# A change to a kernel

A Trainium2 kernel in raw Bass. Each change is traced through the code before it is run; then its result is given, and at the end why.

## The inputs

From the reference program:

~~~python
D_MODEL = 1024
BATCH = 1
SEQ = 512
DEPTH = 1
CHUNK = 64
MIX_WIDTH = D_MODEL
LRU_WIDTH = MIX_WIDTH // 2
ATT_WIDTH = MIX_WIDTH - LRU_WIDTH
LRU_BLOCKS = 8
LRU_BLOCK_W = LRU_WIDTH // LRU_BLOCKS
CONV_W = 4
LRU_C = 8.0
ATT_HEADS = 8
ATT_HEAD_DIM = ATT_WIDTH // ATT_HEADS
Q_BLOCK = 128
D_FF = -(-8 * D_MODEL // (3 * 256)) * 256
IN_COLS = 2 * LRU_WIDTH + 3 * ATT_WIDTH
EPS = 1e-6
CONV_WIDTH = D_MODEL // 2
CONV_GROUPS = 8
CONV_K = 3
ATTN_HEADS = 8
HEAD_DIM = 64
ATTN_WIDTH = ATTN_HEADS * HEAD_DIM
N_BRANCH = 2
FFN_HIDDEN = 2816
FFN_CONV_K = 3
IN_SPLITS = (CONV_WIDTH, CONV_WIDTH, CONV_WIDTH, ATTN_WIDTH, ATTN_WIDTH, ATTN_WIDTH, ATTN_HEADS, N_BRANCH * D_MODEL)
IN_WIDTH = sum(IN_SPLITS)
_drawn_inputs = setup_inputs
def setup_inputs(seed=0):
    out = dict(first_inputs(seed))
    for name, value in second_inputs(seed + 1).items():
        if name != "x":
            out[name + "_2"] = value
    return out
def setup_inputs(seed=0):
    import zlib
    import numpy as np
    out = dict(_drawn_inputs(seed))
    spreads = {}
    factors = {'b_rg': 8.0,
     'b_ig': 8.0,
     'norm_mix_g_2': 2.859,
     'b_gate_2': 8.0,
     'norm_ffn_g_2': 12.461,
     'norm_f_g_2': 7.704}
    for name, (base, spread) in spreads.items():
        noise = np.random.default_rng([zlib.crc32(name.encode()), seed]).standard_normal(out[name].shape)
        drawn = base * np.exp(spread * noise) if base else spread * noise
        out[name] = __import__('jax').numpy.asarray(drawn.astype(out[name].dtype))
    for name, factor in factors.items():
        out[name] = (out[name] * factor).astype(out[name].dtype)
    return out
~~~

## The kernel

This version passes the check below. Parts that the changes do not touch are left out, as marked.

~~~python
from contextlib import ExitStack
import concourse.bass as bass
from concourse import mybir
F32 = mybir.dt.float32
F32R = mybir.dt.float32r
BF16 = mybir.dt.bfloat16
ALU = mybir.AluOpType
ACT = mybir.ActivationFunctionType
P = 128
TOKENS = 512
D = 1024
DC = D // P
TB = TOKENS // P
WIDTH = 512
WC = WIDTH // P
HEADS = 8
HD = WIDTH // HEADS
# ... lines 18 to 20 left out
SCALE = HD ** -0.5
# ... lines 22 to 24 left out
ROWS_B = SLAB // WIDTH
FFN_STEPS = FF // COLS_A
CAUSAL = sum(TOKENS - P * b for b in range(TB))
HALF = TOKENS // 2
# ... lines 29 to 32 left out
ROWS = [("norm_mix", 8), ("norm_ffn", 8), ("norm_final", 8), ("conv_w", 16), ("conv_b", 4), ("b_rg", 4),
        ("b_ig", 4), ("lru_lambda", 4), ("norm_lru_out", 4), ("norm_att_out", 4), ("norm_mix_g_2", 8),
# ... lines 35 to 82 left out
S_K = _cols_a("w_in", 3 * WIDTH, WIDTH)
S_V = _add("w_in", "B", 0, ROWS_B, 4 * WIDTH, WIDTH)
# ... lines 85 to 94 left out
F_AT = 6 * WIDTH
# ... lines 96 to 106 left out
S_GA = _cols_a("w_in_2", F_AT + HEADS + D, D)
# ... lines 108 to 117 left out
GROUP = []
_g = -1
for _s in range(N_SLABS):
    _inner = (_s in (S_V + 1, S_V2 + 1)
# ... lines 122 to 135 left out
def _shares_count(g):
    s = GROUP.index(g)
    return s < S_LG or S_Q <= s < S_FFN or S_K2 <= s < S_GC or S_OC2 <= s < S_GA or S_OA2 <= s < S_O2
EVICTED_BEFORE = [sum(_shares_count(k) for k in range(g)) for g in range(GROUP[-1] + 1)]
def freed(g):
    s = GROUP.index(g)
    if S_LG <= s < S_Q:
        return "lg_ready", 2 * (s - S_LG + 1)
    if S_FFN <= s < S_DOWN:
        return ("ffn_up" if (s - S_FFN) % 2 else "ffn_gate"), 2 * ((s - S_FFN) // 2 + 1)
    if S_DOWN <= s < S_K2:
        return "src_ready", src_count(C_MIX2 + (WC if s == S_DOWN else 2 * WC) - 1)
    if S_GC <= s < S_OC2:
        return "gate_pre", 2 * (s - S_GC + 1)
    if S_GA <= s < S_OA2:
        return "gate_pre", DC + 2 * (s - S_GA + 1)
    if S_O2 <= s < S_UP:
        return "src_ready", src_count(C_UP2 + 2 * (s - S_O2) + 1)
    if S_UP <= s < S_DOWN2:
        return "up_scaled", 2 * (s - S_UP + 1)
# ... lines 156 to 161 stand in the diff
SQ_DONE = [8, 12, 16, 24, 39, 40, 48]
RSTD_AT = [0, 1, 2, 0, 1, 2, 0]
TURN = [0, 1, 2, 3, 5, 4, 6]
def two_blocks(nc, t, out):
    with ExitStack() as ctx:
        def sb(name, shape, dt=F32, where=None):
            return (where or ctx).enter_context(nc.sbuf_tensor(name, shape, dt))
        def sem(name):
            return ctx.enter_context(nc.semaphore(name))
        xT = sb("xT", [P, DC, TOKENS])
        raw = sb("raw", [P, 2, SLAB])
        w_hi = sb("w_hi", [P, 2, SLAB], F32R)
        w_lo = sb("w_lo", [P, 2, SLAB], F32R)
# ... lines 175 to 194 left out
        act_hi = sb("act_hi", [P, DC, TOKENS], F32R, act_scope)
        act_lo = sb("act_lo", [P, DC, TOKENS], F32R, act_scope)
        scope = ExitStack()
        hid_hi = sb("hid_hi", [P, FC, TOKENS], F32R, scope)
        hid_lo = sb("hid_lo", [P, FC, TOKENS], F32R, scope)
        scope.close()
        hid = sb("hid", [P, FC, TOKENS], F32, scope)
        part_hi = sb("part_hi", [P, 3, 4 * HALF], F32R, scope)
        part_lo = sb("part_lo", [P, 3, 4 * HALF], F32R, scope)
        x_buf = [sb("x_buf0", [P, SLAB], F32, scope), sb("x_buf1", [P, SLAB], F32, scope),
# ... lines 205 to 207 left out
                 nc.alloc_sbuf_tensor_at("y_buf2", [P, 3 * WIDTH], F32, offset=act_base + 4 * 3 * WIDTH)]
        scope.close()
        lx = sb("lx", [P, WC, TOKENS], F32, scope)
        inner = ExitStack()
        soft_hi = sb("soft_hi", [P, 2, CAUSAL], F32R, inner)
        inner.close()
        lg = sb("lg", [P, WC, TOKENS], F32, scope)
        xc = sb("xc", [P, WC, TOKENS], F32, scope)
        xin = sb("xin", [P, TB, D], F32, inner)
        first_rows = sb("first_rows", [FIRST_ROWS, P], F32, inner)
        rows = sb("rows", [NROWS - FIRST_ROWS, P], F32, inner)
        tap_rows = sb("tap_rows", [TAP_ROWS, 2, P], F32, inner)
        inner.close()
# ... lines 221 to 227 stand in the diff
        root_t = sb("root_t", [P, 2, TOKENS], F32, inner)
        lru_rc = sb("lru_rc", [P, TOKENS], F32, inner)
        lru_a = sb("lru_a", [P, TOKENS], F32, inner)
        inner.close()
        stick = sb("stick", [P, 2, CAUSAL], F32, inner)
        soft = sb("soft", [P, 2, CAUSAL], F32, inner)
        att = sb("att", [P, 2, CAUSAL], F32, inner)
        inner.close()
        sb("stick_place", [P, 2, CAUSAL], F32, inner)
        soft_lo = sb("soft_lo", [P, 2, CAUSAL], F32R, inner)
        inner.close()
        scope.close()
        m_hi = sb("m_hi", [P, DC, TOKENS], F32R, inner)
        inner.close()
        q2 = sb("q2", [P, WC, TOKENS], F32, scope)
        k2 = sb("k2", [P, WC, TOKENS], F32, scope)
        v2 = sb("v2", [P, TB, WIDTH], F32, scope)
        gc = sb("gc", [P, DC, TOKENS], F32, scope)
        fsum = sb("fsum", [HEADS, 2, TOKENS], F32, inner)
        f_split = sb("f_split", [HEADS, 2, TOKENS], F32R, inner)
        inner.close()
        ga = sb("ga", [P, DC, TOKENS], F32, scope)
        m_lo = sb("m_lo", [P, DC, TOKENS], F32R, inner)
        inner.close()
        neg_f = sb("neg_f", [P, HEADS, TOKENS], F32, scope)
        conv_p = sb("conv_p", [P, WC, TOKENS], F32, inner)
        conv_u = sb("conv_u", [P, WC, TOKENS], F32, inner)
        inner.close()
        z_hi = sb("z_hi", [P, WC, TOKENS], F32R, inner)
# ... lines 257 to 262 stand in the diff
        act_scope.close()
        xnat = sb("xnat", [P, TB, D], F32, act_scope)
        gain_out = sb("gain_out", [P, D], F32, act_scope)
        junk = sb("junk", [P, WIDTH], F32, act_scope)
        act_scope.close()
        psum = ctx.enter_context(nc.psum_tensor("psum", [P, 8, TOKENS], F32))
        x_in = [sem(f"x_in{b}") for b in range(TB)]
        first_in, row_in = sem("first_in"), sem("row_in")
        bd_in, gain_in = sem("bd_in"), sem("gain_in")
        raw_in = [sem("raw_in0"), sem("raw_in1")]
        x_chain = [sem(f"x_chain{j}") for j in range(3)]
        y_chain = [sem(f"y_chain{j}") for j in range(3)]
        x_added = [sem(f"x_added{j}") for j in range(3)]
        y_added = [sem(f"y_added{j}") for j in range(3)]
# ... lines 277 to 285 left out
        slab_done = sem("slab_done")
        evicted = sem("evicted")
        src_ready = sem("src_ready")
        act_hi_ready, act_lo_ready = sem("act_hi_ready"), sem("act_lo_ready")
        sq_ready, sq_summed = sem("sq_ready"), sem("sq_summed")
        ssq_done, root_done, rstd_ready = sem("ssq_done"), sem("root_done"), sem("rstd_ready")
        dve_step = sem("dve_step")
        act_step = sem("act_step")
        conv_done, gates_done, gate_read, tanh_done = sem("conv_done"), sem("gates_done"), sem("gate_read"), sem("tanh_done")
        root_t_done, gelu_done = sem("root_t_done"), sem("gelu_done")
        row_turned = sem("row_turned")
        lg_ready = sem("lg_ready")
        lru_scaled = sem("lru_scaled")
        v_half, v_read = sem("v_half"), sem("v_read")
        early_done, early_read = sem("early_done"), sem("early_read")
        z_done, z_abs, z_log, soft_ready = sem("z_done"), sem("z_abs"), sem("z_log"), sem("soft_ready")
        soft_hi_ready, soft_lo_ready = sem("soft_hi_ready"), sem("soft_lo_ready")
        suffix_done, att_ready, pv_done = sem("suffix_done"), sem("att_ready"), sem("pv_done")
        ffn_gate, ffn_silu = sem("ffn_gate"), sem("ffn_silu")
        ffn_up, ffn_hidden = sem("ffn_up"), sem("ffn_hidden")
        hid_hi_ready, hid_lo_ready = sem("hid_hi_ready"), sem("hid_lo_ready")
        sum_made, part_hi_ready, part_lo_ready = sem("sum_made"), sem("part_hi_ready"), sem("part_lo_ready")
# ... lines 308 to 313 stand in the diff
        gate_pre, gate_ready = sem("gate_pre"), sem("gate_ready")
        s_done, s_max, p_exp, p_ready2, pt_done, pt_ready = sem("s_done"), sem("s_max"), sem("p_exp"), sem("p_ready2"), sem("pt_done"), sem("pt_ready")
        pv2_done = sem("pv2_done")
        up_scaled, up_tap, up_conv, up_silu = sem("up_scaled"), sem("up_tap"), sem("up_conv"), sem("up_silu")
        up_mid = sem("up_mid")
        up_hidden, up_hi, up_lo = sem("up_hidden"), sem("up_hi"), sem("up_lo")
        rows_done, xn_gained, xn_scaled = sem("rows_done"), sem("xn_gained"), sem("xn_scaled")
        xn_inverse = sem("xn_inverse")
        xn_turned, xn_ready, xn_sum, xn_root, xn_out, stored = sem("xn_turned"), sem("xn_ready"), sem("xn_sum"), sem("xn_root"), sem("xn_out"), sem("stored")
        def col(name, j, n=P):
            return par[0:n, AT[name] + j:AT[name] + j + 1]
        def tap_col(tap, chunk):
            return par[:, bass.ds(chunk + (NROWS + tap * 2 * FC), 1)]
# ... lines 327 to 347 left out
        def _(sp):
            def load_slab(s, i=None):
# ... lines 350 to 356 left out
                dst = home(s, nk * nc_).rearrange("p (k n) -> p k n", k=nk)
                sp.dma_start(dst, src).then_inc(landed(s)[0], 16)
# ... lines 359 to 386 left out
            for s in range(S_DOWN, S_K2):
# ... lines 388 to 390 left out
                if s == S_DOWN + 2:
                    sp.wait_ge(slab_done, S_DOWN)
# ... lines 393 to 398 left out
            for s in range(S_DOWN2, N_SLABS):
                load_slab(s)
                if s == S_DOWN2 + 2:
                    sp.wait_ge(slab_done, S_DOWN2)
# ... lines 403 to 410 left out
        def _(pool):
# ... lines 412 to 446 left out
            for rs in ((N_MIX,), (N_LRU,), (N_ATT,), (N_FFN,), (N_FINAL, N_MIX2), (N_FFN2,)):
                if rs[0] == N_FINAL:
                    for s in range(S_DOWN, S_K2):
                        add_block(s)
                for c in range(4 if rs[0] in (N_LRU, N_ATT) else DC):
                    for r in rs:
                        pool.wait_ge(sq_ready, n + 1)
                        if c == 0:
                            if r >= 2:
                                pool.wait_ge(ssq_done, r - 1)
                            ins = g.tensor_copy(acc[:, r % 2], sq[:, n % 2])
                        else:
                            pool.wait_ge(sq_summed, n)
# ... lines 460 to 465 stand in the diff
                    g.memset(gate_bd[:], 0.0).then_inc(bd_zeroed, 1)
        @block.scalar
        def _(act):
            A = nc.scalar.activation
            state = {"sq": 0}
            def split_w(s, i=None, last=False):
                if s >= N_SLABS:
                    return
                step = 0 if i is None else i
                n = SLABS[s][3] * SLABS[s][5] if i is None else SLAB
                act.wait_ge(*landed(s, step))
                if s >= 2:
                    act.wait_ge(slab_done, s - 1 + step * 2)
                A(w_hi[:, s % 2, 0:n], home(s, n), ACT.Copy).then_inc(w_hi_ready, 1)
            def square(src, scale=1.0):
                n = state["sq"]
                if n >= 2:
                    act.wait_ge(sq_summed, n - 1)
                A(sq[:, n % 2], src, ACT.Square, scale=scale).then_inc(sq_ready, 1)
                state["sq"] += 1
            def split_act(q, hi, src, gain, free=None):
                act.wait_ge(src_ready, src_count(q))
                if free is not None:
                    act.wait_ge(slab_done, free)
                A(hi, src, ACT.Copy, scale=gain).then_inc(act_hi_ready, 1)
            def root(r, src):
                act.wait_ge(ssq_done, r + 1)
                A(rstd[:, RSTD_AT[r]], src, ACT.Sqrt, bias=eps[:, 0:1],
                  scale=1.0 / (WIDTH if r in (N_LRU, N_ATT) else D)).then_inc(root_done, 1)
# ... lines 495 to 499 left out
            for c in range(DC):
                split_act(C_MIX + c, act_hi[:, c], xT[:, c], col("norm_mix", c))
                square(xT[:, c])
# ... lines 503 to 510 left out
            for s in range(0, S_V + 1):
                if s == S_V:
                    root(N_LRU, psum[:, 6])
# ... lines 514 to 518 left out
                if 2 <= s < 2 + WC:
# ... lines 520 to 522 left out
                    if c >= 2:
                        act.wait_ge(src_ready, C_LRU + c - 1)
                    A(gate_t[:, c % 2], psum[:, b + 2], ACT.Sigmoid, bias=col("b_rg", c)).then_inc(act_step, 1)
                    A(gate_i[:, c % 2], psum[:, b + 3], ACT.Sigmoid, bias=col("b_ig", c)).then_inc(gate_read, 1)
# ... lines 527 to 530 left out
                    act.wait_ge(tanh_done, c + 1)
                    A(root_t[:, c % 2], gate_t[:, c % 2], ACT.Sqrt).then_inc(root_t_done, 1)
                if 4 <= s < 4 + WC:
                    act.wait_ge(src_ready, C_LRU + s - 3)
                    square(lx[:, s - 4])
            nc.scalar.preload_act_table_set("natural_log_exp_and_others")
            def log_part(h):
                z = stick[:, h % 2]
                act.wait_ge(z_done, h + 1)
                b = head_bank(h)
                A(z, psum[:, b:b + 3].rearrange("p b n -> p (b n)")[:, 0:CAUSAL], ACT.Abs).then_inc(z_abs, 1)
                act.wait_ge(z_abs, h + 1)
                A(z, z, ACT.Exp, scale=-1.0).then_inc(act_step, 1)
                act.wait_ge(act_step, WC + h + 1)
# ... lines 545 to 552 stand in the diff
                    act.wait_ge(pv_done, h - 1)
                b = head_bank(h)
                for n0, n1 in ((0, TOKENS), (TOKENS, CAUSAL)):
                    A(att[:, h % 2, n0:n1], psum[:, b:b + 3].rearrange("p b n -> p (b n)")[:, n0:n1], ACT.Exp).then_inc(att_ready, 1)
            log_part(0)
            log_part(1)
            weights(0)
            split_w(S_V + 3)
            for h in range(HEADS):
                if 1 < h + 1 < HEADS:
                    log_part(h + 1)
                if h:
                    weights(h)
                if LRU_HEAD <= h < LRU_HEAD + WC:
                    c = h - LRU_HEAD
                    act.wait_ge(lru_scaled, c + 1)
                    split_act(C_LRU + c, act_hi[:, c], lx[:, c], col("norm_lru_out", c), S_V + 2)
# ... lines 570 to 572 left out
            for s in range(S_OUT_LRU, S_FFN):
# ... lines 574 to 576 left out
                if s >= S_OUT_ATT:
                    for c in range(4 * (s - S_OUT_ATT), 4 * (s - S_OUT_ATT) + 4):
                        split_act(C_FFN + c, act_hi[:, c], xT[:, c], col("norm_ffn", c), S_OUT_ATT if c < WC else S_FFN)
                        square(xT[:, c])
# ... lines 581 to 586 left out
            def split_part(n):
                if n >= N_PARTS:
                    return
                if n >= 3:
                    act.wait_ge(slab_done, S_DOWN + n - 2)
# ... lines 592 to 595 left out
            def keep_product(bank, dst):
                A(dst.rearrange("p a n -> p (a n)"), psum[:, bank:bank + 2].rearrange("p a n -> p (a n)"),
                  ACT.Copy).then_inc(product_kept, 1)
            def mix2_operand(pos):
                c = MIX2_ORDER[pos]
                if pos == 0:
                    act.wait_ge(src_ready, src_count(C_MIX2 + WC - 1))
                split_act(C_MIX2 + pos, act_hi[:, c], xT[:, c], gain_both[:, c:c + 1])
                square(xT[:, c])
                square(xT[:, c], col("norm_final", c))
# ... lines 606 to 616 left out
            for n in range(N_PARTS - 1):
                split_w(S_DOWN + n + 2)
                split_part(n + 3)
                if n in (2, 5):
                    act.wait_ge(slab_done, S_DOWN + n + 1)
# ... lines 622 to 631 left out
            root(N_FINAL, psum[:, b + 2])
            n_gate = 0
            for s in range(S_K2, S_OA2 - 1):
# ... lines 635 to 647 left out
                if S_GC <= s < S_OC2 or S_GA <= s < S_OA2 - 1:
                    for j in range(2):
                        m = n_gate % DC
                        dst = gc[:, m] if n_gate < DC else ga[:, m]
                        act.wait_ge(gate_pre, n_gate + 1)
                        A(dst, tmp[:, n_gate % 4], ACT.Sigmoid, bias=col("b_gate_2", n_gate)).then_inc(gate_ready, 1)
                        n_gate += 1
                if s in (S_CB, S_CB + 1):
                    for c in range(2 * (s - S_CB), 2 * (s - S_CB) + 2):
                        split_act(C_Z2 + c, z_hi[:, c], conv_u[:, c], 1.0)
# ... lines 658 to 665 left out
            for h in range(HEADS):
# ... lines 667 to 672 left out
                if h >= 2 and h % 2 == 0:
                    c = (h - 2) // 2
                    act.wait_ge(pv2_done, 2 * c + 2)
                    A(act_hi[:, WC + c], psum[:, pair_bank(c)], ACT.Copy).then_inc(act_hi_ready, 1)
# ... lines 677 to 679 left out
            A(act_hi[:, DC - 1], psum[:, pair_bank(WC - 1)], ACT.Copy).then_inc(act_hi_ready, 1)
            act.wait_ge(gate_pre, 2 * DC)
            for m in (DC - 2, DC - 1):
                A(ga[:, m], ga[:, m], ACT.Sigmoid, bias=col("b_gate_2", DC + m)).then_inc(gate_ready, 1)
            for s in range(S_OA2, S_UP):
                split_w(s + 2)
                if s < S_O2:
                    for m in range(4 * (s - S_OA2), 4 * (s - S_OA2) + 4):
                        split_act(C_M2 + m, m_hi[:, m], gc[:, m], 1.0)
                else:
                    for c in range(2 * (s - S_O2), 2 * (s - S_O2) + 2):
                        split_act(C_UP2 + c, act_hi[:, c], xT[:, c], col("norm_ffn_g_2", c))
                        square(xT[:, c])
# ... lines 693 to 735 left out
        def _(dve):
            V = nc.vector
            steps = {"n": 0, "evicted": 0}
# ... lines 739 to 741 left out
            def settle():
                if steps["n"]:
                    dve.wait_ge(dve_step, steps["n"])
                if steps["evicted"]:
                    dve.wait_ge(evicted, steps["evicted"])
            def free(ins):
                steps["evicted"] += 1
                ins.then_inc(evicted, 1)
# ... lines 750 to 757 left out
            def split_act(q, hi, lo, src, gain=None):
                dve.wait_ge(act_hi_ready, q + 1)
                if gain is None:
                    ins = V.tensor_tensor(lo, src, hi.bitcast(F32), ALU.subtract)
                else:
                    ins = V.scalar_tensor_tensor(lo, src, gain, hi.bitcast(F32), ALU.mult, ALU.subtract)
                ins.then_inc(act_lo_ready, 1)
            def finished(s, i=None):
                dve.wait_ge(slab_done, s + 1 + (0 if i is None else 2 * i))
# ... lines 767 to 776 left out
            for c in range(DC):
                dve.wait_ge(x_turned, c + 1)
                V.tensor_copy(xT[:, c], psum[:, c]).then_inc(src_ready, 1)
                if c == 0:
                    dve.wait_ge(par_ready, 1)
                else:
                    split_act(C_MIX + c - 1, act_hi[:, c - 1], act_lo[:, c - 1], xT[:, c - 1], col("norm_mix", c - 1))
            split_act(C_MIX + DC - 1, act_hi[:, DC - 1], act_lo[:, DC - 1], xT[:, DC - 1], col("norm_mix", DC - 1))
# ... lines 785 to 808 left out
            def conv(c):
                mark(V.tensor_scalar(xc[:, c], lx[:, c], col("conv_w", 3 * WC + c), col("conv_b", c), ALU.mult, ALU.add))
                for d in range(1, 4):
                    settle()
                    ins = V.scalar_tensor_tensor(xc[:, c, d:], lx[:, c, 0:TOKENS - d], col("conv_w", (3 - d) * WC + c),
# ... lines 814 to 818 left out
            def lru(c):
# ... lines 820 to 835 left out
                V.tensor_tensor(lx[:, c], lru_rc[:, :], lg[:, c], ALU.mult).then_inc(src_ready, 1)
                dve.wait_ge(src_ready, C_LRU + c + 1)
            inverse(N_MIX)
            for s in range(S_LX, S_V):
                finished(s)
                for j in range(2):
# ... lines 842 to 847 left out
                    elif s < S_K:
                        ins = V.scalar_tensor_tensor(qT[:, c], bank(s, j), SCALE, R(N_MIX), ALU.mult, ALU.mult)
                    else:
                        ins = V.tensor_tensor(kT[:, c], bank(s, j), R(N_MIX), ALU.mult)
# ... lines 852 to 865 left out
            inverse(N_LRU)
            finished(S_V)
            split_w(S_V + 2)
            def head_columns(h):
                b = head_bank(h)
                return psum[:, b:b + 3].rearrange("p b n -> p (b n)")[:, 0:CAUSAL]
            def log_part(h):
                dve.wait_ge(z_log, h + 1)
                if h >= 2:
                    dve.wait_ge(suffix_done, h - 1)
                V.scalar_tensor_tensor(soft[:, h % 2], head_columns(h), 0.0, stick[:, h % 2],
                                       ALU.max, ALU.add).then_inc(soft_ready, 1)
                dve.wait_ge(soft_ready, h + 1)
                V.tensor_copy(soft_hi[:, h % 2, P:], soft[:, h % 2, P:]).then_inc(soft_hi_ready, 1)
                dve.wait_ge(soft_hi_ready, h + 1)
                V.tensor_tensor(soft_lo[:, h % 2, P:], soft[:, h % 2, P:], soft_hi[:, h % 2, P:].bitcast(F32),
# ... lines 882 to 888 stand in the diff
            log_part(0)
            for c in range(WC):
                V.tensor_tensor(lx[:, c], lx[:, c], R(N_LRU), ALU.mult).then_inc(lru_scaled, 1)
            dve.wait_ge(lru_scaled, WC)
            finished(S_V + 1)
            for b in (0, 1):
                ins = V.tensor_scalar(v[:, b], bank(S_V + 1, b), small[:, 32 + b:33 + b], None, ALU.mult)
            free(ins)
            log_part(1)
            split_w(S_V + 3)
            for h in range(HEADS):
                if LRU_HEAD < h <= LRU_HEAD + WC:
                    c = h - LRU_HEAD - 1
                    split_act(C_LRU + c, act_hi[:, c], act_lo[:, c], lx[:, c], col("norm_lru_out", c))
                if h > EARLY_HEAD and early_part(h - 1) and early_part(h - 1)[1]:
                    m = early_part(h - 1)[0]
                    dve.wait_ge(early_done, m + 1)
                    V.tensor_tensor(xT[:, m], psum[:, 1], xT[:, m], ALU.add).then_inc(early_read, 1)
                if 1 < h + 1 < HEADS:
                    log_part(h + 1)
                if h >= 2 and h % 2 == 0:
# ... lines 910 to 920 stand in the diff
                    c = 4 * (s % 2) + m
                    ins = V.tensor_tensor(xT[:, c], bank(s, m), xT[:, c], ALU.add)
                    mark(ins) if m < 3 else free(ins)
                split_w(s + 2)
            inverse(N_ATT)
            settle()
            dve.wait_ge(early_read, EARLY)
            for s in (S_OUT_ATT, S_OUT_ATT + 1):
                finished(s)
                for m in range(4):
                    c = 4 * (s % 2) + m
                    ins = V.tensor_tensor(tmp[:, m % 2], bank(s, m), R(N_ATT), ALU.mult)
                    mark(ins) if m < 3 else free(ins)
                    settle()
                    V.tensor_tensor(xT[:, c], xT[:, c], tmp[:, m % 2], ALU.add).then_inc(src_ready, 1)
                    dve.wait_ge(src_ready, src_count(C_FFN + c))
                    if m:
                        split_act(C_FFN + c - 1, act_hi[:, c - 1], act_lo[:, c - 1], xT[:, c - 1], col("norm_ffn", c - 1))
                split_act(C_FFN + c, act_hi[:, c], act_lo[:, c], xT[:, c], col("norm_ffn", c))
# ... lines 940 to 972 left out
            def make_sum(n):
# ... lines 974 to 977 left out
                dst, one, two = ((k0b, k0b, k1b), (k0a, k0a, k0b), (k1a, k1a, k0a), (k0b, k1b, k0a))[n // 3]
                V.tensor_tensor(dst, one, two, ALU.subtract).then_inc(sum_made, 1)
# ... lines 980 to 986 left out
            for n in range(N_PARTS - 1):
# ... lines 988 to 1004 left out
                if n == 17:
# ... lines 1006 to 1009 left out
                    for m in range(WC):
                        V.tensor_tensor(xT[:, WC + m, HALF:], xT[:, WC + m, HALF:], rest[:, m], ALU.add).then_inc(src_ready, 1)
                if n in (18, 19):
                    for pos in range(2 * (n - 18), 2 * (n - 18) + 2):
                        c = MIX2_ORDER[pos]
                        dve.wait_ge(src_ready, src_count(C_MIX2 + pos))
                        split_act(C_MIX2 + pos, act_hi[:, c], act_lo[:, c], xT[:, c], gain_both[:, c:c + 1])
            for m in range(WC):
# ... lines 1018 to 1022 left out
                V.tensor_tensor(xT[:, m, HALF:], psum[:, PRODUCT_BANK[6] + m // 2, m % 2 * HALF:(m % 2 + 1) * HALF],
                                xT[:, m, HALF:], ALU.add).then_inc(src_ready, 1)
                dve.wait_ge(src_ready, src_count(C_MIX2 + pos))
                if m:
                    split_act(C_MIX2 + pos - 1, act_hi[:, m - 1], act_lo[:, m - 1], xT[:, m - 1], gain_both[:, m - 1:m])
            split_act(C_MIX2 + DC - 1, act_hi[:, WC - 1], act_lo[:, WC - 1], xT[:, WC - 1], gain_both[:, WC - 1:WC])
# ... lines 1029 to 1034 left out
            both = R(N_MIX2)
            n_gate = 0
            for s in range(S_K2, S_OA2 - 1):
# ... lines 1038 to 1043 left out
                elif s < S_V2:
                    for j in range(2):
                        if s < S_Q2:
                            ins = V.tensor_tensor(k2[:, c0 + j], bank(s, j), both, ALU.mult)
                        else:
                            ins = V.scalar_tensor_tensor(q2[:, c0 + j], bank(s, j), SCALE, both, ALU.mult, ALU.mult)
# ... lines 1050 to 1058 left out
                elif s < S_CIN:
                    for j in range(2):
                        ins = V.tensor_tensor(conv_p[:, c0 + j], bank(s, j), both, ALU.mult)
                    free(ins)
                elif s < S_GC:
                    for j in range(2):
                        ins = V.tensor_tensor(tmp[:, 4 + j], bank(s, j), both, ALU.mult)
                    free(ins)
                elif s < S_OC2 or s >= S_GA:
                    for j in range(2):
                        if n_gate >= 4:
                            dve.wait_ge(gate_ready, n_gate - 3)
                        V.tensor_tensor(tmp[:, n_gate % 4], bank(s, j), both, ALU.mult).then_inc(gate_pre, 1)
# ... lines 1072 to 1089 left out
                if s == S_K2:
                    inverse(N_FINAL)
                if S_K2 <= s < S_K2 + 4:
                    for c in (2 * (s - S_K2), 2 * (s - S_K2) + 1):
                        dve.wait_ge(sq_ready, SQ_DONE[N_MIX2])
                        mark(V.scalar_tensor_tensor(xT[:, c], xT[:, c], col("norm_final", c), R(N_FINAL), ALU.mult, ALU.mult))
                if S_CIN <= s < S_CB:
# ... lines 1097 to 1101 left out
                    for j in range(2):
                        c = c0 + j
                        mark(V.tensor_scalar(conv_u[:, c], conv_p[:, c], col("conv_mix_w_2", 2 * WC + c), None, ALU.mult))
                    for d in range(1, 3):
                        settle()
                        for j in range(2):
                            c = c0 + j
                            mark(V.scalar_tensor_tensor(conv_u[:, c, d:], conv_p[:, c, 0:TOKENS - d],
                                                        col("conv_mix_w_2", (2 - d) * WC + c), conv_u[:, c, d:],
                                                        ALU.mult, ALU.add))
                if S_CB <= s < S_GC:
                    settle()
                    for j in range(2):
                        c = c0 + j
                        V.tensor_tensor(conv_u[:, c], conv_u[:, c], tmp[:, 4 + j], ALU.mult).then_inc(src_ready, 1)
                    dve.wait_ge(src_ready, src_count(C_Z2 + c0 + 1))
                if S_CB < s <= S_CB + 2:
                    for c in range(2 * (s - S_CB - 1), 2 * (s - S_CB)):
                        split_act(C_Z2 + c, z_hi[:, c], z_lo[:, c], conv_u[:, c])
            def largest(h):
# ... lines 1122 to 1125 left out
                for n, i in enumerate(QUERY_ORDER):
                    dve.wait_ge(s_done, 3 * h + (1, 2, 2, 3)[n])
# ... lines 1128 to 1143 left out
            for j in range(2):
                V.tensor_tensor(ga[:, DC - 2 + j], bank(S_OA2 - 1, j), both, ALU.mult).then_inc(gate_pre, 1)
            split_w(S_OA2 + 1)
            for h in range(HEADS):
                if h + 1 < HEADS:
                    largest(h + 1)
                if h >= 2 and h % 2 == 0:
                    c = (h - 2) // 2
                    split_act(C_O2 + c, act_hi[:, WC + c], act_lo[:, WC + c], psum[:, pair_bank(c)])
                if h + 1 < HEADS:
                    normalise(h + 1)
            split_act(C_O2 + WC - 1, act_hi[:, DC - 1], act_lo[:, DC - 1], psum[:, pair_bank(WC - 1)])
            for s in range(S_OA2, S_O2):
# ... lines 1157 to 1159 left out
                for m in range(4):
# ... lines 1161 to 1164 left out
                    V.tensor_tensor(gc[:, c], gc[:, c], tmp[:, m], ALU.add).then_inc(src_ready, 1)
                    dve.wait_ge(src_ready, src_count(C_M2 + c))
                    if m:
                        split_act(C_M2 + c - 1, m_hi[:, c - 1], m_lo[:, c - 1], gc[:, c - 1])
                split_act(C_M2 + c, m_hi[:, c], m_lo[:, c], gc[:, c])
                split_w(s + 2)
            for s in range(S_O2, S_UP):
                finished(s)
                for j in range(2):
                    c = 2 * (s - S_O2) + j
                    V.tensor_tensor(xT[:, c], bank(s, j), xT[:, c], ALU.add).then_inc(src_ready, 1)
                split_w(s + 2)
                dve.wait_ge(src_ready, src_count(C_UP2 + c))
                for c in (c - 1, c):
                    split_act(C_UP2 + c, act_hi[:, c], act_lo[:, c], xT[:, c], col("norm_ffn_g_2", c))
# ... lines 1180 to 1252 left out
        def _(pe):
            mm = nc.tensor.matmul
            sems = {"evicted": evicted, "lg_ready": lg_ready, "ffn_gate": ffn_gate, "ffn_up": ffn_up,
                    "gate_pre": gate_pre, "src_ready": src_ready, "up_scaled": up_scaled, "xn_sum": xn_sum}
# ... lines 1257 to 1266 left out
            def product(dst, stationary, moving, first, last):
                mm(dst, stationary[0], moving[0], start=first, stop=False)
                mm(dst, stationary[0], moving[1], start=False, stop=False)
                return mm(dst, stationary[1], moving[0], start=False, stop=last)
# ... lines 1271 to 1273 left out
            def act_part(chunk, t0=0, n=TOKENS):
                return act_hi[:, chunk, t0:t0 + n], act_lo[:, chunk, t0:t0 + n]
            def slab_a(s, q=None, i=None, part=act_part, order=range(DC)):
# ... lines 1277 to 1283 left out
                ins.then_inc(slab_done, 1)
            def slab_b(s, part, q=None, order=(0, 1, 2, 3), before_last=None):
# ... lines 1286 to 1295 left out
                ins.then_inc(slab_done, 1)
            def slab_v(s, part, before=lambda k: None):
# ... lines 1298 to 1306 left out
                ins.then_inc(slab_done, 1)
            def sum_squares(r, bank):
                pe.wait_ge(sq_summed, SQ_DONE[r])
                mm(psum[:, bank], ones[:], acc[:, r % 2], start=True, stop=True).then_inc(ssq_done, 1)
            def turn_row(row, bank):
                for tb in range(TB):
                    ins = mm(psum[:, bank, tb:tb + 1], row[:, tb * P:(tb + 1) * P], ident[:, 0:1],
# ... lines 1314 to 1328 left out
            for s in range(S_V):
                if s == 0:
                    pe.wait_ge(src_ready, 2)
                    pe.wait_ge(const_bf, 6)
                if s == S_Q:
                    pe.wait_ge(evicted, 2)
# ... lines 1335 to 1341 left out
                    for j in range(2):
                        ins = nc.tensor.transpose(psum[:, 7, NROWS + j * TAP_ROWS:NROWS + (j + 1) * TAP_ROWS], tap_rows[:, j],
                                                  ident[0:TAP_ROWS, 0:TAP_ROWS])
                    ins.then_inc(par_done, 1)
                if 2 <= s < 2 + WC:
                    c = s - 2
                    if c == 0:
                        pe.wait_ge(bd_in, 64)
                    if c >= 2:
                        pe.wait_ge(gate_read, c - 1)
                    pe.wait_ge(conv_done, c + 1)
                    b = bank_of(GROUP[s])
                    mm(psum[:, b + 2], gate_bd[:, 0, c], xc[:, c], start=True, stop=True)
# ... lines 1355 to 1363 stand in the diff
                    n = TOKENS - kb * P
                    ins = mm(psum[p:p + HD, bank, kb * P:TOKENS], v_rows[:, kb, h * HD:(h + 1) * HD],
                             weights[:, h % 2, KEY_AT[kb]:KEY_AT[kb] + n], start=kb == 0, stop=kb == TB - 1,
# ... lines 1367 to 1378 stand in the diff
            def suffix(h):
                pairs = [(kb, jb) for kb in (0, 1, 3, 2) for jb in range(kb, TB)]
                def part(kb, jb, source, kind):
                    n = TOKENS - jb * P
                    weights = neg_tri if jb == kb else neg_ones
                    return mm(columns(h, KEY_AT[kb] + (jb - kb) * P, n), weights[:].bitcast(F32) if kind == F32 else weights[:],
                              source[:, h % 2, KEY_AT[jb]:KEY_AT[jb] + n], start=False, stop=True, skip_group_check=True)
                pe.wait_ge(soft_ready, h + 1)
                for kb, jb in pairs:
                    if jb == TB - 1:
                        part(kb, jb, soft, F32)
                for source, ready in ((soft_hi, soft_hi_ready), (soft_lo, soft_lo_ready)):
                    pe.wait_ge(ready, h + 1)
                    for kb, jb in pairs:
                        if jb < TB - 1:
                            ins = part(kb, jb, source, F32R)
                ins.then_inc(suffix_done, 1)
            def values_kq(h):
                pe.wait_ge(att_ready, 2 * h + 2)
                if h >= 2 and h % 2 == 0:
                    pe.wait_ge(src_ready, C_ATT + h // 2)
# ... lines 1400 to 1402 left out
            slab_v(S_V, 0, lambda k: sum_squares(N_LRU, 6) if k == ROWS_B - 1 else None)
            wait_freed(GROUP[S_V] - 1)
            pe.wait_ge(root_done, N_LRU + 1)
            pe.wait_ge(row_read, 1)
            scores_kq(0)
            wait_w(S_V + 1)
            for tb in (2, 3, 0, 1):
# ... lines 1410 to 1412 left out
                for k in range(ROWS_B):
                    ins = product(psum[:, bank_of(GROUP[S_V]) + tb], act_part(ROWS_B + k, tb * P, P), w_part(S_V + 1, k, 0, WIDTH),
# ... lines 1415 to 1417 left out
            ins.then_inc(slab_done, 1)
            suffix(0)
            wait_freed(GROUP[S_V])
# ... lines 1421 to 1442 left out
            pe.wait_ge(src_ready, C_ATT + WC)
# ... lines 1444 to 1446 left out
            slab_b(S_OUT_ATT, lambda k: act_part(WC + k), q=C_ATT)
# ... lines 1448 to 1460 left out
            def down_rows(s_down, between):
                for s in range(s_down, s_down + 2 * DOWN_SLABS):
# ... lines 1463 to 1482 left out
                    else:
                        ins.then_inc(slab_done, 1)
                        between(s)
            up(S_FFN, C_FFN, N_FFN)
            def seven_product(n, k, m):
                at, slot = PRODUCT_BANK[n // 3], n % 3
                dst = psum[:, at + m // 2, m % 2 * HALF:(m % 2 + 1) * HALF]
# ... lines 1490 to 1492 left out
                mm(dst, wh, hi, start=fresh, stop=False, skip_group_check=True)
                mm(dst, wh, lo, start=False, stop=False, skip_group_check=True)
                return mm(dst, wl, hi, start=False, stop=True, skip_group_check=True)
            pe.wait_ge(ffn_gate, 2 * FFN_STEPS)
            for n in range(N_PARTS):
# ... lines 1498 to 1518 left out
                ins.then_inc(slab_done, 1)
            for s in list(range(S_K2, S_V2)) + list(range(S_CC, S_OA2 - 1)):
                if s == S_OC2:
                    pe.wait_ge(negf_ready, HEADS)
                if S_OC2 <= s < S_GA:
# ... lines 1524 to 1527 left out
                if s == S_K2:
                    sum_squares(N_FINAL, bank_of(GROUP[s]) + 2)
                    sum_squares(N_MIX2, bank_of(GROUP[s]) + 3)
                if s == S_Q2:
                    pe.wait_ge(rstd_ready, TURN[N_MIX2] + 1)
                    turn_row(rstd[:, RSTD_AT[N_MIX2]], bank_of(GROUP[s]) + 3)
                if s == S_V2 - 1:
                    pe.wait_ge(row_turned, 2)
                    slab_v(S_V2, 0)
                    slab_v(S_V2 + 1, 1)
                if S_CC <= s < S_CC + HEADS:
                    h = s - S_CC
                    pe.wait_ge(f_parts, 2)
                    if h == 0:
                        wait_freed(GROUP[S_V2])
                    if h >= 2:
                        pe.wait_ge(negf_ready, h - 1)
                    row = ident_r[:, h:h + 1].broadcast_to([HEADS, P])
# ... lines 1546 to 1557 stand in the diff
                        ins.then_inc(s_done, 1)
            def turn_probs(h):
                pe.wait_ge(s_max, TB * (h + 1))
                for n, i in enumerate(QUERY_ORDER):
                    pe.wait_ge(p_ready2, TB * h + n + 1)
                    for kb in range(i + 1):
                        ins = nc.tensor.transpose(columns(h, KEY_AT[kb] + (i - kb) * P, P),
                                                  probs[:, h % 2, QUERY_AT[i] + kb * P:QUERY_AT[i] + (kb + 1) * P], ident[:])
                ins.then_inc(pt_done, 1)
            def values_qk(h):
                pe.wait_ge(pt_ready, 2 * h + 2)
                if h >= 4 and h % 2 == 0:
                    pe.wait_ge(act_lo_ready, C_O2 + h // 2 - 1)
                values(h, probs_T, v2, pair_bank(h // 2)).then_inc(pv2_done, 1)
# ... lines 1572 to 1580 left out
            ins.then_inc(slab_done, 1)
# ... lines 1582 to 1607 left out
            ins.then_inc(slab_done, 1)
# ... lines 1609 to 1628 left out
NAMES = ["x", "norm_mix", "w_in", "conv_w", "conv_b", "w_rg", "b_rg", "w_ig", "b_ig", "lru_lambda", "norm_lru_out",
         "norm_att_out", "w_out", "norm_ffn", "w_ffn_in", "w_ffn_out", "norm_final", "norm_mix_g_2", "w_in_2", "b_f_2",
# ... lines 1631 to 1646 left out
~~~

## The check

Each version is built for the chip and then run in the instruction-level simulator with its race detector on. The run must end, and the outputs must be finite and agree with the reference within bounds. A version can fail by a data race, a semaphore race, a deadlock, NaN or inf, wrong values, a read of memory that it has not written, or a refusal by the build. The simulator fills memory that was never written with NaN and refuses most reads of bytes that still belong to an earlier tile.

## Change 1, to the kernel above

~~~diff
--- before.py
+++ after.py
@@ -156,6 +156,7 @@
     if S_DOWN2 <= s:
         return "xn_sum", TB * ((s - S_DOWN2) // DOWN_SLABS + 1)
     return "evicted", 1 + EVICTED_BEFORE[g]
+K_EVICTED = 1 + EVICTED_BEFORE[GROUP[S_K]]
 C_MIX, C_LRU, C_ATT, C_FFN, C_MIX2, C_Z2, C_O2, C_M2, C_UP2 = 0, 8, 12, 16, 24, 32, 36, 40, 48
 N_MIX, N_LRU, N_ATT, N_FFN, N_FINAL, N_MIX2, N_FFN2 = range(7)
 SQ_FIRST = [0, 8, 12, 16, 24, 25, 40]
@@ -221,7 +222,7 @@
         qT = sb("qT", [P, WC, TOKENS], F32, scope)
         kT = sb("kT", [P, WC, TOKENS], F32, scope)
         v = sb("v", [P, TB, WIDTH], F32, scope)
-        yatt = sb("yatt", [P, WC, TOKENS], F32, scope)
+        k_odd = sb("k_odd", [P, WC, TOKENS], F32, scope)
         gate_bd = sb("gate_bd", [P, 2, WC, P], F32, inner)
         gate_t = sb("gate_t", [P, 2, TOKENS], F32, inner)
         gate_i = sb("gate_i", [P, 2, TOKENS], F32, inner)
@@ -257,6 +258,7 @@
         z_lo = sb("z_lo", [P, WC, TOKENS], F32R, inner)
         inner.close()
         probs = sb("probs", [P, 2, CAUSAL], F32, inner)
+        q_odd = sb("q_odd", [P, 3, TOKENS], F32, inner)
         probs_T = tmp[:, 0:5].rearrange("p a n -> p (a n)").rearrange("p (a n) -> p a n", a=2)
         inner.close()
         scope.close()
@@ -308,6 +310,8 @@
         product_kept, rest_begun, half_done = sem("product_kept"), sem("rest_begun"), sem("half_done")
         xn_sq, xn_mean = sem("xn_sq"), sem("xn_mean")
         f_abs = sem("f_abs")
+        pad_zeroed, odd_copied, k_padded = sem("pad_zeroed"), sem("odd_copied"), sem("k_padded")
+        q_pad_zeroed, q_odd_copied, q_padded = sem("q_pad_zeroed"), sem("q_odd_copied"), sem("q_padded")
         ms2_ready, f_pre, f_exp, f_ln, f_sum = sem("ms2_ready"), sem("f_pre"), sem("f_exp"), sem("f_ln"), sem("f_sum")
         f_parts = sem("f_parts")
         negf_done, negf_ready = sem("negf_done"), sem("negf_ready")
@@ -460,6 +464,32 @@
                             ins = g.tensor_tensor(acc[:, r % 2], acc[:, r % 2], sq[:, n % 2], ALU.add)
                         ins.then_inc(sq_summed, 1)
                         n += 1
+                if rs[0] == N_LRU:
+                    pool.wait_ge(sq_summed, n)
+                    g.memset(k_odd[0:HD], 0.0).then_inc(pad_zeroed, 1)
+                    pool.wait_ge(pad_zeroed, 1)
+                    for c in range(WC):
+                        pool.wait_ge(evicted, K_EVICTED + c // 2)
+                        if c:
+                            pool.wait_ge(k_padded, c)
+                        g.tensor_copy(k_odd[HD:P, c], kT[HD:P, c]).then_inc(odd_copied, 1)
+                        pool.wait_ge(odd_copied, c + 1)
+                        g.memset(kT[HD:P, c], 0.0).then_inc(k_padded, 1)
+                    pool.wait_ge(k_padded, WC)
+                if rs[0] == N_FINAL:
+                    pool.wait_ge(slab_done, S_GA)
+                    pool.wait_ge(sq_summed, n)
+                    g.memset(q_odd[0:HD], 0.0).then_inc(q_pad_zeroed, 1)
+                    pool.wait_ge(q_pad_zeroed, 1)
+                    for c in range(WC):
+                        if c:
+                            pool.wait_ge(q_padded, c)
+                        if c == WC - 1:
+                            pool.wait_ge(s_done, 2 * 3)
+                        g.tensor_copy(q_odd[HD:P, c % 3], q2[HD:P, c]).then_inc(q_odd_copied, 1)
+                        pool.wait_ge(q_odd_copied, c + 1)
+                        g.memset(q2[HD:P, c], 0.0).then_inc(q_padded, 1)
+                    pool.wait_ge(q_padded, WC)
                 if rs[0] == N_MIX:
                     pool.wait_ge(x_turned, DC)
                     pool.wait_ge(par_done, 2)
@@ -545,8 +575,8 @@
                 A(z, z, ACT.Ln, bias=1.0).then_inc(z_log, 1)
             def att_operand(c):
                 act.wait_ge(src_ready, C_ATT + c + 1)
-                square(yatt[:, c])
-                split_act(C_ATT + c, act_hi[:, WC + c], yatt[:, c], col("norm_att_out", c), S_V + 2)
+                square(qT[:, c])
+                split_act(C_ATT + c, act_hi[:, WC + c], qT[:, c], col("norm_att_out", c), S_V + 2)
             def weights(h):
                 act.wait_ge(suffix_done, h + 1)
                 if h >= 2:
@@ -882,7 +912,7 @@
                                 ALU.subtract).then_inc(soft_lo_ready, 1)
             def att_out(c):
                 dve.wait_ge(pv_done, 2 * c + 2)
-                V.tensor_copy(yatt[:, c], psum[:, 0]).then_inc(src_ready, 1)
+                V.tensor_copy(qT[:, c], psum[:, 0]).then_inc(src_ready, 1)
             dve.wait_ge(v_half, 1)
             for b in (2, 3):
                 V.tensor_scalar(v[:, b], bank(S_V + 1, b), small[:, 32 + b:33 + b], None, ALU.mult).then_inc(v_read, 1)
@@ -910,11 +940,11 @@
                     att_out((h - 2) // 2)
                 if h >= 4 and h % 2 == 0:
                     c = (h - 4) // 2
-                    split_act(C_ATT + c, act_hi[:, WC + c], act_lo[:, WC + c], yatt[:, c], col("norm_att_out", c))
+                    split_act(C_ATT + c, act_hi[:, WC + c], act_lo[:, WC + c], qT[:, c], col("norm_att_out", c))
             att_out(WC - 1)
             c = WC - 2
-            split_act(C_ATT + c, act_hi[:, WC + c], act_lo[:, WC + c], yatt[:, c], col("norm_att_out", c))
-            split_act(C_ATT + WC - 1, act_hi[:, DC - 1], act_lo[:, DC - 1], yatt[:, WC - 1], col("norm_att_out", WC - 1))
+            split_act(C_ATT + c, act_hi[:, WC + c], act_lo[:, WC + c], qT[:, c], col("norm_att_out", c))
+            split_act(C_ATT + WC - 1, act_hi[:, DC - 1], act_lo[:, DC - 1], qT[:, WC - 1], col("norm_att_out", WC - 1))
             for s in (S_OUT_LRU, S_OUT_LRU + 1):
                 finished(s)
                 for m in range(EARLY if s == S_OUT_LRU else 0, 4):
@@ -1355,9 +1385,6 @@
                     mm(psum[:, b + 3], gate_bd[:, 1, c], xc[:, c], start=True, stop=True).then_inc(gates_done, 1)
             def columns(h, at, n):
                 return psum[:, head_bank(h) + at // TOKENS, at % TOKENS:at % TOKENS + n]
-            def head_rows(x, h, t0, n):
-                p = HD * (h % 2)
-                return x[p:p + HD, h // 2, t0:t0 + n]
             def values(h, weights, v_rows, bank):
                 p = HD * (h % 2)
                 for kb in range(TB):
@@ -1367,12 +1394,15 @@
                              skip_group_check=True)
                 return ins
             def scores_kq(h):
+                if h % 2 == 0:
+                    pe.wait_ge(k_padded, h // 2 + 1)
+                keys, both = (k_odd if h % 2 else kT)[:, h // 2], qT[:, h // 2]
                 for kb in (1, 3, 0, 2):
                     if h >= 2 and kb in (1, 0):
                         pe.wait_ge(att_ready, 2 * (h - 2) + (1 if kb else 2))
                     n = TOKENS - kb * P
                     dst = columns(h, KEY_AT[kb], n)
-                    mm(dst, head_rows(kT, h, kb * P, P), head_rows(qT, h, kb * P, n), start=kb != 3, stop=False,
+                    mm(dst, keys[:, kb * P:(kb + 1) * P], both[:, kb * P:TOKENS], start=kb != 3, stop=False,
                        skip_group_check=True)
                     ins = mm(dst[:, 0:P], ident_bf[:], mask_kq[:], start=False, stop=True, skip_group_check=True)
                 ins.then_inc(z_done, 1)
@@ -1546,12 +1576,16 @@
                     mm(psum[:, bank_of(GROUP[s]) + 3], row, f_split[:, 0], start=True, stop=False)
                     mm(psum[:, bank_of(GROUP[s]) + 3], row, f_split[:, 1], start=False, stop=True).then_inc(negf_done, 1)
             def scores_qk(h):
+                c = h // 2
+                if h % 2 == 0:
+                    pe.wait_ge(q_padded, c + 1)
+                queries = q_odd[:, c % 3] if h % 2 else q2[:, c]
                 for i in QUERY_ORDER:
                     if h >= 2 and i >= 2:
                         pe.wait_ge(pt_ready, 2 * (h - 2) + (1 if i == 3 else 2))
                     n = P * (i + 1)
                     dst = columns(h, QUERY_AT[i], n)
-                    mm(dst, head_rows(q2, h, i * P, P), head_rows(k2, h, 0, n), start=i != 0, stop=False,
+                    mm(dst, queries[:, i * P:(i + 1) * P], k2[:, c, 0:n], start=i != 0, stop=False,
                        skip_group_check=True)
                     ins = mm(dst[:, i * P:n], ident_bf[:], mask_qk[:], start=False, stop=True, skip_group_check=True)
                     if i != 2:
~~~

### Trace

**Step 1. The hunks, in order.**
- `K_EVICTED = 1 + EVICTED_BEFORE[GROUP[S_K]]`: a new constant for semaphore `evicted`.
- `yatt` becomes `k_odd`, same shape and place.
- `q_odd` [P, 3, 512] is placed after `probs` in `inner`.
- Six new semaphores.
- Pool: after the N_LRU sums, zero `k_odd[0:HD]`, copy `kT[HD:P, c]` out, zero it. After N_FINAL/N_MIX2, the same for `q2` with three `q_odd` slots.
- ACT `att_operand`, DVE `att_out` and the DVE splits: `yatt` becomes `qT`.
- PE: `head_rows` is removed. `scores_kq` waits `k_padded` and `scores_qk` waits `q_padded`. Both contract over 128 partitions.

**Step 2. Arithmetic.** For even h the stationary operand is `kT[:, c]`, whose partitions 64..127 are zero, against all of `qT[:, c]`. The sum keeps only rows 0..63, which is head 2c. For odd h, `k_odd[:, c]` has zero in 0..63 and the old `kT` rows above, which leaves head 2c+1. The key slice `keys[:, kb*P:(kb+1)*P]` is [128, 128], and `both[:, kb*P:TOKENS]` has n = 512, 384, 256, 128, matching `dst`. In `scores_qk`, `queries[:, i*P:(i+1)*P]` against `k2[:, c, 0:n]` with n = P(i+1) matches too. Dtypes, start flags and output partitions do not change. Zero times a finite value adds nothing.

**Step 3. Which `evicted` value covers K?** `freed` gives `1 + EVICTED_BEFORE[g]` as the count once group g is out. Each A slab here, LX, LG, Q and K, carries two chunks. LX slabs 0,1 count 2, which agrees with `pe.wait_ge(evicted, 2)` at S_Q. LG slabs are not counted. Q gives 3 and 4, so K gives 5 and 6, and K_EVICTED = 5. Pool waits 5, 5, 6, 6 for c = 0..3. Slab S_K writes chunks 0,1 and S_K+1 writes 2,3. The `free` sits on the last DVE write of the slab. The Trainium skill calls the VectorE queue strict FIFO, so the j = 0 write is earlier. The `free` line for these slabs is left out, but `freed` relies on it. Values agree.

**Step 4. Pool against itself in the K block.** Could the zeroing overtake the copy on another Q7 core? Pool waits `odd_copied >= c+1` between `tensor_copy(k_odd[HD:P, c], kT[HD:P, c])` and `memset(kT[HD:P, c])`. It also waits `pad_zeroed` before the first copy. First trip: pad_zeroed 1, evicted 5, copy, odd_copied 1, memset, k_padded 1. Last trip: evicted 6, k_padded 3, copy, odd_copied 4, memset, k_padded 4. All operands are SBUF, so the PSUM ban on GpSimd does not matter.

**Step 5. PE against Pool in the K block.** `scores_kq(h)` waits `k_padded >= h//2+1` on even h: 1, 2, 3, 4 for h = 0, 2, 4, 6. Odd h follows on the same queue. The increment for chunk c comes after the wait on its copy and on `pad_zeroed`, so both halves of `k_odd[:, c]` and of `kT[:, c]` are written. Pool then writes only higher chunks.

**Step 6. Can the K block deadlock?** Pool first needs `sq_summed` 12, its own increments, fed by ACT squares at s = 4..7. It then needs `evicted` 6, from DVE at slab 7, which waits for PE's `slab_done` 8. PE issues slabs 0..7 before `scores_kq(0)`. `sum_squares(N_LRU, 6)` needs `sq_summed` 12, which precedes the block. The next Pool work is N_ATT, fed by attention outputs. There is no cycle.

**Step 7. The place of `k_odd`.** Offsets in `scope`: lx 0, lg 8K, xc 16K, qT 24K, kT 32K, v 40K, k_odd 48K..56K. `xin` is 16K from 24K, and the row tensors end near 42K, so no early printed tenant lies below the Pool memset. Later, `hid` takes 0..44K and `part_hi` 44K..56K. Their inputs follow `ffn_gate`/`ffn_up`, which DVE raises after PE's `slab_done` for slabs that stand after the head-7 scores on PE's queue. The readers of `k_odd` have finished by then.

**Step 8. `qT` as attention output.** Does `tensor_copy(qT[:, c], psum[:, 0])` overwrite queries still needed? DVE waits `pv_done >= 2c+2`. Head 2c+1's values need `att_ready`, hence its scores, and PE completes matmuls in order. For c = 0 at h = 2, PE may be scoring head 4, which reads chunk 2. For c = 3 the wait is 8, the end. ACT reads after `src_ready` C_ATT+c+1, while the DVE split waits `act_hi_ready`, which ACT raises after reading. `hid` over `qT` follows PE's `act_lo_ready` wait in `slab_b(S_OUT_ATT, …, q=C_ATT)`. The square precedes the split on ACT. This closes as `yatt` did, with the added PE reader ordered by `pv_done`.

**Step 9. The place of `q_odd`.** In `inner` after `neg_f`: `probs` is 2·1280·4 = 10240 B and `q_odd` 6144 B, ending at 16384. `z_hi` plus `z_lo` also end at 16384, so there is no growth. It does lie on `z_lo` (8192..16384) and `conv_u`. Pool waits `slab_done >= S_GA`, so the slabs S_OC2..S_GA-1, the readers of z, are complete. DVE and ACT reads of `conv_u` feed `act_lo_ready`/`act_hi_ready`; PE waited on `act_lo_ready`, which DVE raises after its own wait on `act_hi_ready`. The old bytes are free.

**Step 10. `q2` before the Pool copy.** DVE writes `q2` at the S_Q2 slabs, and PE reuses those banks only after the evictions, long before S_GA. The order DVE, PE, Pool holds through `slab_done`. No earlier reader of `q2` is printed.

**Step 11. Slot reuse.** c = 0, 1, 2 use slots 0, 1, 2, and c = 3 uses slot 0 again after `s_done >= 6`. DVE's `3*h + (1,2,2,3)[n]` shows three increments per head, the last query block included. So 6 means head 1's last mask matmul is complete, and every slot-0 read before it. Head 1 is the only odd head of c = 0. Slot 1 is not reused, nor is slot 2. Inside the block, `q_odd_copied` and `q_padded` order the Pool instructions as in step 4.

**Step 12. Can the Q block deadlock?** `scores_qk` is defined after PE's loop over slabs up to S_OA2-2, so PE has passed S_GA before calling it. Heads 0 and 1 need only q_padded 1; c = 3 needs them. Heads 6 and 7 need q_padded 4, available after head 1. Pool's blocked time holds no work that printed lines need: N_MIX2 sums are complete and N_FFN2 squares come after attention.

**Step 13. Later tenants.** `hid_hi` and `hid_lo` span 0..88K but are written after up, past attention. `m_hi` over `q2`/`k2` follows `src_ready` C_M2, also after attention. Whether a left-out line loads into `x_buf1` (near 76K and up) during the second attention is not visible. `add_block` is printed only for S_DOWN..S_K2, and `conv_u` occupied that place afterwards.

**Step 14. Weighing.** No fault was found. The riskiest new access is Pool's write of `q_odd` over `z_lo`, closed by `pool.wait_ge(slab_done, S_GA)`. Next is slot 0's reuse, closed by `pool.wait_ge(s_done, 2 * 3)`. The version is expected to pass; what remains open lies in left-out lines.

Verdict before the run: it passes the check (chance of passing: 88 in 100).

### Result

The version passed the check. It also gave the right result on a Trainium2 chip.

## Why change 1 passed

A near version failed with a data race:

~~~text
RaceCondition: Serialization hazard (Pool instruction with Q7 core 0 writing SBUF partitions 64-79 then Pool instruction with Q7 core 4 writing SBUF partitions 64-79): the earlier instruction is Pool instruction #43 and engine Pool is only synchronized with Pool instructions through #42 when the current instruction issues; two Q7 cores both reading, or both writing, the same 16 SBUF partitions at the same time can corrupt data and hang the Pool engine (seen on trn2 hardware). Make the Pool engine wait for the earlier instruction's completion before it issues the current one.
Earlier instruction:
[cut]
~~~

From that version to this one:

~~~diff
--- before.py
+++ after.py
@@ -476,4 +476,5 @@
                         pool.wait_ge(odd_copied, c + 1)
                         g.memset(kT[HD:P, c], 0.0).then_inc(k_padded, 1)
+                    pool.wait_ge(k_padded, WC)
                 if rs[0] == N_FINAL:
                     pool.wait_ge(slab_done, S_GA)
@@ -489,4 +490,5 @@
                         pool.wait_ge(q_odd_copied, c + 1)
                         g.memset(q2[HD:P, c], 0.0).then_inc(q_padded, 1)
+                    pool.wait_ge(q_padded, WC)
                 if rs[0] == N_MIX:
                     pool.wait_ge(x_turned, DC)
~~~

The easiest place to break is the exit of the K block on Pool. Its last instruction, `g.memset(kT[HD:P, c], 0.0).then_inc(k_padded, 1)` with c = 3, starts at partition 64, so Q7 core 0 writes partitions 64-79. The next Pool work printed is the N_ATT copy `g.tensor_copy(acc[:, r % 2], sq[:, n % 2])`, on all 128 partitions, where core 4 writes 64-79. The rule that decides, from the message, is that two Q7 cores must not write the same 16 partitions at once. The Trainium skill's page on the GPSIMD engine adds that consecutive Pool instructions are no barrier between cores.

The copy's other waits do not cover it. `ssq_done` of at least 1 is older. The first attention square needs the values of heads 0 and 1 and, because ACT runs `log_part(4)` before `att_operand(0)`, the scores of head 4; for these PE waited only `k_padded` 3. `pool.wait_ge(k_padded, WC)` covers it. The near version lacked that line, and its message gives core 0 then core 4 on partitions 64-79. The pair is likely this memset and this copy.

Inside the loop, `pad_zeroed`, `odd_copied` and `k_padded` keep each Pool instruction behind the one before. At entry `pool.wait_ge(sq_summed, n)` does so.

The trace in hindsight. The forecast was right, but the trace closed only part of the real risk. Step 4 asked about another Q7 core and closed the copy-to-memset order within the loop; it stopped at "k_padded 4" and never quoted `pool.wait_ge(k_padded, WC)`, on which the exit depends. Step 14 ranked `q_odd` over `z_lo` as riskiest, and the near run shows the exit was the tighter place. Steps 3, 10, 12 and 13 rested partly on left-out lines; the pass settles for the simulator, and the correct chip result supports, that no unseen access spoiled these places in those runs.

To carry over. When a change adds Pool instructions on a partition slice that starts above 0, check each neighbour on Pool, above all the first full-partition one after the added block, for a wait on completion, since the cores are counted from the start partition.
